# A change to a kernel

A Trainium2 kernel in raw Bass. Each change is traced through the code before it is run; then its result is given, and at the end why.

## The inputs

From the reference program:

~~~python
D_MODEL = 1024
BATCH = 1
SEQ = 256
DEPTH = 1
HEAD_DIM = 64
ATTN_GROUPS = ((128, 1), (512, 4), (2048, 16))
N_GROUPS = len(ATTN_GROUPS)
ATTN_HEADS_PER_GROUP = 4
ATTN_GROUP_WIDTH = ATTN_HEADS_PER_GROUP * HEAD_DIM
Q_BLOCK = 128
ROPE_THETA = 10000.0
RWKV_HEADS = 8
RWKV_WIDTH = RWKV_HEADS * HEAD_DIM
DECAY_LORA = 32
ICLR_LORA = 32
GATE_LORA = 96
RWKV_GN_EPS = 64e-5
D_FF = 4 * D_MODEL
PLE_DIM = 256
NORM_EPS = 1e-6
ATTN_QKV_COLS = 3 * N_GROUPS * ATTN_GROUP_WIDTH
RWKV_SPLITS = (RWKV_WIDTH, 2 * RWKV_WIDTH, 3 * RWKV_WIDTH,
               3 * RWKV_WIDTH + DECAY_LORA, 3 * RWKV_WIDTH + DECAY_LORA + ICLR_LORA)
RWKV_COLS = 3 * RWKV_WIDTH + DECAY_LORA + ICLR_LORA + GATE_LORA
GATE_COLS = 2 * D_MODEL
IN_COLS = ATTN_QKV_COLS + RWKV_COLS + GATE_COLS
SB_HEADS = 4
DSA_HEADS = 4
NSA_HEADS = 4
BRANCH_WIDTH = 4 * HEAD_DIM
IDX_HEADS = 4
IDX_DIM = 64
DSA_TOPK = 256
CMP_LEN = 32
CMP_STRIDE = 16
CMP_HIDDEN = 128
SEL_LEN = 64
SEL_TOPN = 16
WINDOW = 512
def setup_inputs(seed=0):
    out = dict(first_inputs(seed))
    for name, value in second_inputs(seed + 1).items():
        if name != "x":
            out[name + "_2"] = value
    return out
def setup_inputs(seed=0):
    import zlib
    import numpy as np
    out = dict(_drawn_inputs(seed))
    spreads = {}
    factors = {'rwkv_k_k': 6.16,
     'rwkv_k_a': 3.393,
     'rwkv_ln_w': 3.925,
     'rwkv_ln_b': 4.059,
     'mix_post_norm': 3.843,
     'ffn_pre_norm': 4.05,
     'ffn_post_norm': 4.598,
     'ple_post_norm': 4.829,
     'norm_mix_2': 3.307,
     'cmp_pos_k_2': 8.0,
     'cmp_w1_k_2': 3.588,
     'cmp_w2_k_2': 3.198,
     'cmp_pos_v_2': 6.583,
     'norm_mem_q_2': 8.0,
     'norm_mem_kv_2': 8.0,
     'norm_ffn_2': 2.813}
    for name, (base, spread) in spreads.items():
        noise = np.random.default_rng([zlib.crc32(name.encode()), seed]).standard_normal(out[name].shape)
        drawn = base * np.exp(spread * noise) if base else spread * noise
        out[name] = __import__('jax').numpy.asarray(drawn.astype(out[name].dtype))
    for name, factor in factors.items():
        out[name] = (out[name] * factor).astype(out[name].dtype)
    return out
~~~

## The kernel

This version passes the check below. Parts that the changes do not touch are left out, as marked.

~~~python
from contextlib import ExitStack
import itertools
import math
import numpy as np
import concourse.bass as bass
from concourse import mybir
F32 = mybir.dt.float32
F32R = mybir.dt.float32r
I32 = mybir.dt.int32
ALU = mybir.AluOpType
ACT = mybir.ActivationFunctionType
AX = mybir.AxisListType.X
NEG = -1e30
TAKEN = -3e38
# ... lines 15 to 22 stand in the diff
C_CMA = C_ST + 384
C_CMM = C_CMA + 30
C_COS = C_CMM + 30
C_SIN = C_COS + 256
C_COSC = C_SIN + 256
C_SINC = C_COSC + 256
# ... lines 29 to 35 left out
def shape_constants():
    c = np.zeros((128, C_END), np.float32)
    i = np.arange(128)
    r, s = i[:, None], i[None, :]
    c[:, C_ID:C_ID + 128] = r == s
    c[:, C_SU:C_SU + 128] = r < s
    c[:, C_IU:C_IU + 128] = r <= s
# ... lines 43 to 51 stand in the diff
        if n == 0:
            c[:, C_M0:C_M0 + 64] = (r % 2 == 1) & (s[:, 0:64] == r % 64 - 1)
            c[:, C_M0 + 64:C_M0 + 128] = ((r % 2 == 0) & (s[:, 0:64] == r % 64 + 1)) | (s[:, 0:64] == r % 64)
        else:
            c[:, C_LV + 128 * (n - 1):C_LV + 128 * n] = m | (r == s)
# ... lines 57 to 65 left out
    for t in range(2):
        keep = n <= r + 128 * t
        c[:, C_CMA + 15 * t:C_CMA + 15 * (t + 1)] = np.where(keep, 0, NEG)
        c[:, C_CMM + 15 * t:C_CMM + 15 * (t + 1)] = keep
    inv = np.float32(10000.0) ** (-np.arange(0, 64, 2, dtype=np.float32) / np.float32(64))
# ... lines 71 to 80 stand in the diff
    for name, n in VEC[:-1]:
        a, o = np.asarray(inputs[name]).reshape(-1), VOFF[name]
        if name == "rwkv_mu":
# ... lines 84 to 97 left out
    def up(self, *name, by=1):
        self.n += by
        assert self.value.setdefault(name, self.n) == self.n, (self.handle, name)
        return self.handle
    def land(self, *name):
        return self.up(*name, by=16)
    def at(self, *name):
        assert self.value[name] if Count.known else True, name
        return self, self.value.get(name, 0)
Count.known = False
class Waits:
    def __init__(self, e):
        self.e, self.past = e, {}
    def wait_ge(self, count, value):
        if self.past.get(count, 0) < value:
            self.past[count] = value
            self.e.wait_ge(count.handle, value)
class Blank:
    def then_inc(self, sem, by=1):
        return self
    def wait_ge(self, sem, value):
        return self
# ... lines 120 to 141 left out
    def beside(self, main, side, lag):
        more = self.go("side", side)
        n = 0
        while self.go("main", main):
            n += 1
            if n > lag and more:
                more = self.go("side", side)
        while more:
            more = self.go("side", side)
# ... lines 151 to 192 left out
def rep(ap, n):
    return ap.unsqueeze(1).broadcast_to([ap.shape[0], n, ap.shape[1]])
def halves(bank):
    return bank.rearrange("p (a b) -> p a b", a=2)
# ... lines 197 to 206 left out
def program(nc, A, consts, vecs, pt, out):
    with ExitStack() as ctx:
        Count.known = False
        counts = []
        def count(name):
            counts.append(Count(ctx.enter_context(nc.semaphore(name))))
            return counts[-1]
        PSUM = ctx.enter_context(nc.psum_tensor("psum", [128, 8, 512], F32))
# ... lines 215 to 253 left out
        def const(off, n):
            return low[:, OC + off:OC + off + n]
# ... lines 256 to 304 left out
        qk = view3(P + 4096, 12, 256)
        vtok = view3(P + 7168, 2, 768)
        rz1 = [view3(P + 8704 + 1024 * i, 2, 256) for i in range(2)]
        rt1 = [view3(P + 9216 + 1024 * i, 2, 256) for i in range(2)]
# ... lines 309 to 338 left out
        def rope_to(n):
            return RC[:, 6:10:3, :] if n == 5 else RC[:, 10:11, :] if n == 6 else RC[:, 2 * (n - 2):2 * (n - 2) + 2, :]
# ... lines 341 to 343 left out
        rz2 = [view3(P + 23080 + 1024 * i, 2, 256) for i in range(2)]
        rt2 = [view3(P + 23592 + 1024 * i, 2, 256) for i in range(2)]
# ... lines 346 to 387 left out
        plan_2 = [([(0, 256, 0)], [128, 128]), ([(256, 256, 0)], [128, 128]), ([(768, 256, 0)], [128, 128]),
# ... lines 389 to 418 left out
        V_AT, QK_AT, GATE_AT = 7, 10, {2: 16, 3: 18, 0: 20, 1: 22}
# ... lines 420 to 424 left out
        ST = {"st1": Stream("st1", w_in, slots_1, [s for _, s in slots_1], rview3(OR + 2048 * 3, 8, 256), ulr,
# ... lines 426 to 446 left out
        gain_in = {k: count("gain_" + k) for k in ("ff", "pg", "in2", "fi")}
        slot_in = [count(f"slot_in{n}") for n in range(8)]
        ple_pe, ple_act = count("ple_pe"), count("ple_act")
        seam_pe, seam_act, seam_dve, seam_pool = [count("seam_" + n) for n in ("pe", "act", "dve", "pool")]
        head_pe = count("head_pe")
# ... lines 452 to 458 stand in the diff
        wo_pe, wo_act, wo_dve = [count("wo_" + n) for n in ("pe", "act", "dve")]
        down_pe, down_act, down_dve = [count("down_" + n) for n in ("pe", "act", "dve")]
        stick_pe, stick_act, stick_dve = [count("stick_" + n) for n in ("pe", "act", "dve")]
        dsa_pe, dsa_act, dsa_dve = [[count(f"dsa{i}_" + n) for i in range(2)] for n in ("pe", "act", "dve")]
        key_act, key_dve = count("key_act"), count("key_dve")
# ... lines 464 to 476 left out
        def sync_program(e):
# ... lines 478 to 494 left out
            def head(tag, W, slots):
                for n, s in enumerate(slots):
                    load((tag, "head", n), s, [cols(W, c0, w, 0, 8, d0, 256) for c0, w, d0 in HEAD[tag][1][n][0]], head_pe.at(tag, n))
# ... lines 498 to 569 left out
        def tensor_program(e, turns):
# ... lines 571 to 573 left out
            def bank(b):
                for event in free[b]:
                    q.wait_ge(*event)
                return PSUM[:, b, :]
# ... lines 578 to 595 left out
            def turn_parts(tag, i, x, made):
                for b in range(2):
                    q.wait_ge(*made(i, b))
# ... lines 599 to 605 left out
            def seam(tag, i, at_once=False):
                yield
                if at_once:
                    for _ in turn(tag, i, XN):
                        pass
                    yield
# ... lines 612 to 623 stand in the diff
                    for n in range(slots):
                        if i == 0:
                            q.wait_ge(*landed(tag, "head", n))
                            bank(banks[n])
                        w3 = slot3(held(tag, "head", n), 8, 256)
# ... lines 629 to 645 left out
            def feature_chunk(st, j, b, widths, freed, late):
# ... lines 647 to 649 left out
                for h, m in enumerate(widths):
# ... lines 651 to 666 left out
                    if h + 1 == len(widths):
                        t.then_inc(main_pe.up(st.tag, j, 1), 1)
# ... lines 669 to 672 left out
            def wide_chunk(st, j, b, freed):
# ... lines 674 to 676 left out
                for h in range(2):
# ... lines 678 to 687 left out
                    if h == 1:
                        t.then_inc(main_pe.up(st.tag, j, 1), 1)
# ... lines 690 to 693 left out
            def token_range(st, j0, n, w, freed, late):
                nk = 8 // n
                banks = [next(pg), next(pg)]
                for s in range(n):
                    j = j0 + s
                    hi, lo_ = st.hi3(j), rslot3(held(st.tag, j), *st.shape(j)[0:2])
                    for i in range(2):
                        a = slice(128 * i, 128 * i + 128)
                        if s == 0:
                            bank(banks[i])
                        for kk in range(nk):
                            k = nk * s + kk
                            q.wait_ge(*parted(st.tag, j, kk < nk // 2))
                            t = mm3(PSUM[:, banks[i], 0:w], (st.uh[:, k, a], st.ul[:, k, a]), (hi[:, kk, 0:w], lo_[:, kk, 0:w]),
                                    k == 0, k == 7)
                            if kk == nk - 1:
                                t.then_inc(main_pe.up(st.tag, j, i), 1)
                            if kk % 2 == 1:
                                if (s, i, kk) == (0, 0, 1):
                                    late()
                                yield
                        if s == n - 1:
                            free[banks[i]] = freed(i)
# ... lines 717 to 800 left out
            def nothing(*_):
# ... lines 802 to 820 left out
            st1 = ST["st1"]
            for s in range(3):
                turns.alone(feature_chunk(st1, s, next(pg), plan_z[s][1], z_read(s), nothing))
            q.wait_ge(*const_in.at("const"))
            def qkv():
                for s in range(3, 7):
                    yield from feature_chunk(st1, s, next(pg), plan_z[s][1], z_read(s), nothing)
# ... lines 828 to 840 stand in the diff
                    b = next(rw_bank)
                    p = bank(b)
                    for j in range(2):
# ... lines 844 to 1138 left out
            def attention():
                yield
                yield
                for i in range(2):
                    for hh in range(2):
# ... lines 1144 to 1148 left out
                        q.wait_ge(*rope_dve.at("qk", 5, "sum"))
# ... lines 1150 to 1187 left out
                        q.wait_ge(*main_act.at("v", 1, 1))
# ... lines 1189 to 1243 left out
            turns.beside(ff_in("ff"), seam("ff", 1, True), 2)
            down_first("dn1")
            turns.beside(down_second("dn1", lambda i, n: [seam_dve.at("pg", i, "pt", n), seam_act.at("pg", i, "ps", n)]), seam_gate(0), 2)
# ... lines 1247 to 1263 stand in the diff
            def gates_main():
                for r in range(6):
                    yield from token_range(st2, 7 + 2 * r, 2, 512, lambda i, r=r: [main_act.at("g2", r, i)], nothing)
# ... lines 1267 to 1269 left out
            def stick():
                bs = [next(pa2) for _ in range(3)]
                p0, p1 = [bank(b) for b in bs[:2]], bank(bs[2])
                q.wait_ge(*main_act.at("qa", 1))
# ... lines 1274 to 1314 left out
                for i in range(2):
                    q.wait_ge(*main_act.at("vt2", i))
# ... lines 1317 to 1328 left out
            def scores(done, name, i, qc, kc_, W, freed):
# ... lines 1330 to 1332 left out
                q.wait_ge(*rope_pool.at("in2", 5))
# ... lines 1334 to 1353 left out
            def dsa(i):
# ... lines 1355 to 1367 left out
                q.wait_ge(*main_dve.at("vt2", 1))
# ... lines 1369 to 1561 left out
        def scalar_program(e, turns):
            q = Waits(e)
            pa, pg = itertools.cycle((2, 3, 4)), itertools.cycle((0, 1))
            def bank(b):
                return PSUM[:, b, :]
# ... lines 1567 to 1570 left out
            def copy(o, a):
                return e.activation(o, a, ACT.Copy)
            def square(tag, i, src, dst):
                act(dst, src, ACT.Square, accum=norm_ss[tag, i][:, 3:4]).then_inc(seam_act.up(tag, i, "ns"), 1)
            def halves_square(tag, i, made):
                for n in range(2):
                    q.wait_ge(*seam_dve.at(tag, i, made, n))
# ... lines 1578 to 1588 left out
            def split(st, j, parts=(0, 1)):
# ... lines 1590 to 1594 left out
                if j >= 2:
                    q.wait_ge(*main_pe.at(st.tag, j - 2, 1))
                for h in parts:
                    r = slice(nk // 2 * h, nk // 2 * (h + 1))
                    copy(hi[:, r, 0:w], whole[:, r, 0:w]).then_inc(split_act.up(st.tag, j, h), 1)
            def split_u(st, i):
# ... lines 1601 to 1603 left out
                copy(st.uh[:, :, a], uT[:, :, a]).then_inc(split_act.up(st.tag, "u", i), 1)
            head_of = {"st1": "x", "ff": "ff", "st2": "in2", "fn": "fn"}
            def head(tag, st, read):
                slots, plan = HEAD[tag]
                apart = st.both is not None
                for i in range(2):
                    for n in range(slots):
                        for _ in plan[n][1]:
                            yield
                        if i == 0 and n == slots - 1 and apart:
                            split_u(st, 0)
                            if tag == "fn":
                                split(st, 0)
                        if i == 1:
                            if n == 0:
                                if not apart:
                                    split_u(st, 0)
                                split_u(st, 1)
                                if tag == "ff":
                                    split(st, 0)
                            q.wait_ge(*head_pe.at(tag, n))
                            if n == 0 and not apart:
                                split(st, 0)
                            read(n)
            def feature_chunk(st, j, widths, read):
                steps = 1 + len(widths)
                for n in range(steps):
                    if n < 2:
                        split(st, j + 1, (n,))
                    yield
                q.wait_ge(*main_pe.at(st.tag, j, 1))
                read()
                yield
            def token_range(st, j0, n, read):
                nk = 8 // n
                banks = [next(pg), next(pg)]
                for s in range(n):
                    for i in range(2):
                        for r in range(nk // 2):
                            if i == 0 and r < 2:
                                split(st, j0 + s + 1, (r,))
                            yield
                        if s == n - 1:
                            q.wait_ge(*main_pe.at(st.tag, j0 + s, i))
                            read(i, bank(banks[i]))
            def split_wo(tag, n, *events):
# ... lines 1650 to 1653 left out
                for h in range(2):
                    c = slice(1024 * h, 1024 * h + 1024)
                    copy(hi[:, c], whole[:, c]).then_inc(wo_act.up(tag, "hi", n, h), 1)
            def split_down(tag, k, hid_at, last):
# ... lines 1658 to 1664 left out
                copy(rview(base, 1024), slot(held(tag, k // 2))[:, 1024 * (k % 2):1024 * (k % 2) + 1024]).then_inc(down_act.up(tag, "wh", k), 1)
                q.wait_ge(*hid_at(k))
                copy(rview(base + 1024, 256), hid[:, k, :]).then_inc(down_act.up(tag, "ah", k), 1)
# ... lines 1668 to 1670 left out
            e.dma_start(const(0, 128), consts[:, 0:128]).then_inc(id_in.land("id"), 16)
# ... lines 1672 to 1677 left out
            def ple_read(n, i):
                q.wait_ge(*ple_pe.at(i, n))
                copy(pE[:, i, 512 * n:512 * n + 512], bank(2 + (2 * n + i) % 3)).then_inc(ple_act.up(i, n), 1)
# ... lines 1681 to 1683 left out
            st1 = ST["st1"]
# ... lines 1685 to 1691 left out
            e.dma_start(const(128, C_END - 128), consts[:, 128:C_END]).then_inc(const_in.land("const"), 16)
# ... lines 1693 to 1695 left out
            def z_read(s, b):
                pieces = [(64, 0, 1), (96, 1, 1)] if s == 0 else [(128, 0, 2)]
                q.wait_ge(*init_pool.at("zs", s % 2))
# ... lines 1699 to 1701 left out
                for n, (p, j, m) in enumerate(pieces):
                    z = halves(bank(b))[0:p, j:j + m, :]
                    copy(ZS[s % 2][0:p, j:j + m, 1:257], z).then_inc(z_act.up(s, n, "z"), 1)
# ... lines 1705 to 1707 left out
                            .then_inc(z_act.up(s, n) if h + 1 == m else z_act.up(s, n, "t"), 1)
            for s in range(3):
                b = next(pg)
# ... lines 1711 to 1718 stand in the diff
                    yield from feature_chunk(st1, s, plan_z[s][1], lambda: z_read(s, b))
                def read_v(r, w):
                    return lambda i, p: copy(vtok[:, i, 512 * r:512 * r + w], p[:, 0:w]).then_inc(main_act.up("v", r, i), 1)
                yield from token_range(st1, V_AT, 2, read_v(0, 512))
                yield from token_range(st1, V_AT + 2, 1, read_v(1, 256))
# ... lines 1724 to 1726 left out
            def gate(r):
                def read(i, p):
                    if r < 2:
                        q.wait_ge(*rw_pe.at("X21"))
                    act(gates_sb[:, i, 512 * r:512 * r + 512], p, ACT.Tanh, scale=0.5).then_inc(main_act.up("g1", r, i), 1)
                yield from token_range(st1, GATE_AT[r], 2, read)
# ... lines 1733 to 1736 left out
            def rwkv():
# ... lines 1738 to 1750 left out
                for h in range(2):
                    p = bank(next(rw_bank))
                    q.wait_ge(*rw_pe.at("g", h))
                    copy(G4[:, 512 * h:512 * h + 512], p).then_inc(rw_act.up("g", h), 1)
# ... lines 1755 to 1774 left out
                for i in range(2):
                    p = bank(next(rw_bank))
                    q.wait_ge(*rw_pe.at("vt", i))
                    copy(VT[:, i, :], p).then_inc(rw_act.up("vt", i), 1)
                    yield
                next(rw_bank), next(rw_bank)
                def eye(name, i, x):
                    copy(h8(x), rep(const(C_D64 + 64, 64), 8)).then_inc(rw_act.up("eye", name, i), 1)
# ... lines 1783 to 1794 left out
                def turned():
                    q.wait_ge(*z_dve.at(z_last(6)))
                    for n in range(2):
                        p = bank(next(rw_bank))
                        q.wait_ge(*rw_pe.at("bk", n))
                        copy(BK[:, n, :], p).then_inc(rw_act.up("bk", n), 1)
                        yield
                def normed(i, p):
# ... lines 1803 to 1806 left out
                    copy(Y, p).then_inc(rw_act.up("y", i), 1)
# ... lines 1808 to 1826 left out
                def chain():
                    for lv in range(1, 6):
# ... lines 1829 to 1831 left out
                        for i in range(2):
                            oA, oB = bank(next(rw_bank)), bank(next(rw_bank))
                            q.wait_ge(*rw_pe.at("X", i, lv, 0))
                            if lv < 5:
                                copy(XA[i], oA).then_inc(rw_act.up("x", i, lv, 0), 1)
                                q.wait_ge(*rw_pe.at("X", i, lv, 1))
                                copy(XB[i], oB).then_inc(rw_act.up("x", i, lv, 1), 1)
                            else:
                                q.wait_ge(*rw_pe.at("X", i, lv, 1))
                                copy(XB[i][lower], oB[lower]).then_inc(rw_act.up("x", i, lv, 1), 1)
                                copy(XA[i][lower], oA[lower]).then_inc(rw_act.up("xa", i), 1)
                                copy(UA[i][upper], oA[upper]).then_inc(rw_act.up("x", i, lv, 0), 1)
# ... lines 1844 to 1848 left out
                    for i in range(2):
                        copy(XB[i][upper], o[half_rows[i]]).then_inc(rw_act.up("x21", i), 1)
# ... lines 1851 to 1955 left out
            def seam(tag, i, banks):
                for n in range(2):
                    q.wait_ge(*wo_pe.at("wo1", "y", i, n))
                    post_square(tag, i, n, bank(banks[n]))
                halves_square(tag, i, "h")
                for _ in range(3):
                    yield
# ... lines 1963 to 2013 left out
            def seam_ple(i, banks):
                for b in range(2):
                    q.wait_ge(*wo_pe.at("pg", "t", i, b))
                def gate(n):
                    q.wait_ge(*wo_pe.at("pg", "y", i, n))
                    act(half_of(XN, i, n), bank(banks[n]), ACT.Sigmoid).then_inc(seam_act.up("in2", i, "sg", n), 1)
# ... lines 2020 to 2034 left out
            st2 = ST["st2"]
            def read2(n, b):
                if n < 2:
                    copy(QA[:, 2 * n:2 * n + 2, :], halves(bank(b))).then_inc(main_act.up("qa", n), 1)
                else:
                    m = 1 if n == 6 else 2
                    rope_read("in2", n, m, b, rz2[n % 2][:, 0:m, :])
# ... lines 2042 to 2257 left out
        def vector_program(e, turns):
            q = Waits(e)
            pa, pg = itertools.cycle((2, 3, 4)), itertools.cycle((0, 1))
            def bank(b):
                return PSUM[:, b, :]
# ... lines 2263 to 2267 left out
            def norm(tag, i, src, dst):
# ... lines 2269 to 2279 left out
                for n in range(2):
                    c = slice(512 * n, 512 * n + 512)
                    ts(dst[:, c], src[:, c], rs, None, ALU.mult, None).then_inc(seam_dve.up(tag, i, "xn", n), 1)
            def nothing(*_):
# ... lines 2284 to 2341 left out
            def head(tag, st, read, late):
                slots, plan = HEAD[tag]
                apart = st.both is not None
                for i in range(2):
                    for n in range(slots):
                        for _ in plan[n][1]:
                            yield
                        if i == 1:
                            late(n)
                            if n == 0 and tag == "fn":
                                split(st, 0)
                                split_u(st, tag, 0)
                                split_u(st, tag, 1)
                            elif n == 0:
                                split_u(st, tag, 1 if apart else 0)
                                split(st, 0)
                            if n == slots - 1 and not apart:
                                split_u(st, tag, 1)
                            read(n)
            def feature_chunk(st, j, widths, read, late):
                late()
                for n in range(1 + len(widths)):
                    yield
                    if n < 2:
                        split(st, j + 1, (n,))
                read()
                yield
            def token_range(st, j0, n, read, late):
                nk = 8 // n
                banks = [next(pg), next(pg)]
                for s in range(n):
                    for i in range(2):
                        for r in range(nk // 2):
                            if (s, i, r) == (0, 0, 0):
                                late()
                            if (i, r) in ((0, 1), (1, 0)):
                                split(st, j0 + s + 1, (i,))
                            yield
                        if s == n - 1:
                            read(i, bank(banks[i]))
# ... lines 2382 to 2387 left out
            def split_down(tag, k):
# ... lines 2389 to 2391 left out
                q.wait_ge(*down_act.at(tag, "wh", k))
                tt(rview(OR + 2048 * n + 1024 * (k % 2), 1024), slot(n)[:, 1024 * (k % 2):1024 * (k % 2) + 1024],
                   rview(base, 1024).bitcast(F32), ALU.subtract).then_inc(down_dve.up(tag, "wl", k), 1)
# ... lines 2395 to 2403 stand in the diff
            ts(omka, vec("rwkv_k_a", 0, 4), -1.0, 1.0, ALU.mult, ALU.add).then_inc(init_dve.up("omka"), 1)
            ts(ommu, vec("rwkv_mu", 0, 14), -1.0, 1.0, ALU.mult, ALU.add).then_inc(init_dve.up("ommu"), 1)
            st1 = ST["st1"]
# ... lines 2407 to 2418 left out
                            ALU.mult, ALU.add).then_inc(z_dve.up(c), 1)
            for s in range(3):
                next(pg)
# ... lines 2422 to 2433 stand in the diff
                for s in range(3, 7):
                    next(pg)
                    yield from feature_chunk(st1, s, plan_z[s][1], lambda: z_read(s), nothing)
                yield from token_range(st1, V_AT, 2, nothing, nothing)
# ... lines 2438 to 2444 stand in the diff
                for r in (2, 3, 0, 1):
                    yield from gate(r, (lambda: rotate1(5)) if r == 2 else nothing)
            rw_bank = itertools.cycle((4, 5, 6, 7))
            def rwkv():
# ... lines 2449 to 2555 left out
                def strict():
# ... lines 2557 to 2560 left out
                    for i in range(2):
                        for p in range(2):
                            o = bank(next(rw_bank))
                            q.wait_ge(*rw_pe.at("LS", i, p))
                            e.copy_predicated(LS4[i][:, :, p, :], rep(below, 4).bitcast(I32), quarters(o[:, 0:256])).then_inc(rw_dve.up("ls", i, p), 1)
# ... lines 2566 to 2568 left out
                    for i in range(2):
                        q.wait_ge(*rw_dve.at("ls", i, 1))
                        for g, (x, r, w) in enumerate(((XA[i], lower, upper), (XB[i], upper, lower))):
                            tt(h8(x[w]), h8(LS[i][r]), rep(first_sup[r], 8), ALU.mult).then_inc(rw_dve.up("xu", i, g), 1)
                    yield
                def received(i):
                    for p in range(2):
                        o = bank(next(rw_bank))
                        q.wait_ge(*rw_pe.at("LR", i, p))
                        tt(LR4[:, :, p, :], quarters(o), rep(const(C_IU, 128), 4), ALU.mult).then_inc(rw_dve.up("LR", i, p), 1)
                def keyed(i, h):
                    msk = const(C_SU, 256).unsqueeze(1).broadcast_to([128, 2, 256])
                    for p in range(2):
                        o = bank(next(rw_bank))
                        q.wait_ge(*rw_pe.at("M", i, p, h))
                        tt(halves(MN[p][:, 512 * h:512 * h + 512]), halves(o), msk, ALU.mult).then_inc(rw_dve.up("M", i, p, h), 1)
# ... lines 2585 to 2612 left out
                        e.tensor_copy(TL[i][lower], o[half_rows[1 - i]]).then_inc(rw_dve.up("S", i), 1)
# ... lines 2614 to 2724 left out
            def up(tag, events, read, ring=pg):
                for i in range(2):
                    for n in range(2):
                        p = bank(next(ring))
                        q.wait_ge(*up_pe.at(tag, i, n))
                        for event in events:
                            q.wait_ge(*event)
                        read(i, n, p)
                        yield
# ... lines 2734 to 2756 left out
            def seam(tag, i):
                q.wait_ge(*xr_in.at("xr"))
                post_norm(tag, i, {n: bank((0, 2, 1, 3)[2 * i + n]) for n in range(i, 2)}, H, xr)
                norm(tag, i, H[:, i, :], XN[:, i, :])
                if i == 0:
                    gained(tag, 1, 0, bank(1))
                yield
                yield from turn(tag, i, "ffn_pre_norm", uT)
                if i == 1:
                    split_u(ST[tag], tag, 0)
# ... lines 2767 to 2771 left out
            def relu2(n, b):
                q.wait_ge(*main_act.at("ff", n))
                tt(hid1[:, 2 * n:2 * n + 2, :], halves(bank(b)), rl[n % 2], ALU.mult).then_inc(main_dve.up("ff", n), 1)
            def sums(tag, n, b):
                if n >= 2:
                    q.wait_ge(*main_dve.at(tag, n - 2))
                q.wait_ge(*main_act.at(tag, n, "x"))
                tt(rl[n % 2], PSUM[:, b:b + 2, 0:256], rh[n % 2], ALU.add).then_inc(main_dve.up(tag, n, "x"), 1)
            def relu2_wide(n, b):
                sums("ff", n, b)
                q.wait_ge(*main_dve.at("ff", n, "x"))
                stt(hid1[:, 2 * n:2 * n + 2, :], rl[n % 2], 0.0, rl[n % 2], ALU.max, ALU.mult).then_inc(main_dve.up("ff", n), 1)
            def swiglu_wide(n, b):
                if n < 22:
                    sums("fn", n, b)
                if n - 1 > HEAD["fn"][0]:
                    m = n - 1
                    s, x = sl[m % 2], rl[m % 2]
                    q.wait_ge(*main_act.at("fn", m))
                    tt(s, s, x[:, 0, :], ALU.mult).then_inc(main_dve.up("fn", m, "a"), 1)
                    q.wait_ge(*main_dve.at("fn", m, "a"))
                    tt(hid2[:, m, :], s, x[:, 1, :], ALU.mult).then_inc(main_dve.up("fn", m), 1)
            def swiglu(n, b):
                p, s = bank(b), sl[n % 2]
                q.wait_ge(*main_act.at("fn", n))
                tt(s, s, p[:, 0:256], ALU.mult).then_inc(main_dve.up("fn", n, "a"), 1)
                q.wait_ge(*main_dve.at("fn", n, "a"))
                tt(hid2[:, n, :], s, p[:, 256:512], ALU.mult).then_inc(main_dve.up("fn", n), 1)
# ... lines 2800 to 2849 left out
                yield
                yield from turn("in2", i, "norm_mix_2", uT)
            turns.beside(block(), seam_ple(0), 9)
# ... lines 2853 to 2859 stand in the diff
                    q.wait_ge(*rope_pool.at("in2", 5))
                    for m, half in enumerate(half_rows):
                        e.tensor_copy(RC[half, 8, :], RC[half_rows[0], 9, :]).then_inc(key_dve.up(m), 1)
                    q.wait_ge(*key_dve.at(1))
                    e.tensor_copy(RC[half_rows[0], 9, :], RC[half_rows[1], 9, :]).then_inc(key_dve.up(2), 1)
                q.wait_ge(*main_act.at("vt2", i))
                for d in range(2):
                    e.tensor_copy(vt[:, i, 256:640].rearrange("p (n d v) -> p n d v", n=3, d=2)[:, :, d, :],
                                  p[:, 256:448].rearrange("p (n v) -> p n v", n=3)).then_inc(main_dve.up("vt2", i, d), 1)
                ts(g12[:, 12 * i:12 * i + 12], g12[:, 12 * i:12 * i + 12], 0.5, 0.5, ALU.mult, ALU.add).then_inc(main_dve.up("vt2", i, "g"), 1)
# ... lines 2870 to 2877 stand in the diff
            def read_up2(b):
                def read(i, n, p):
                    m, g = half_of(mt2, i, n), half_of(gate2[b], i, n)
# ... lines 2881 to 2911 left out
            def stick():
# ... lines 2913 to 2927 left out
                for hp in range(2):
# ... lines 2929 to 2931 left out
                    tt(z4[:, hs, 0:256], z4[:, hs, 0:256], halves(p), ALU.subtract).then_inc(stick_dve.up("w", hp, 0), 1)
# ... lines 2933 to 2947 left out
            def scaled(done_a, done_d, name, E, W, den, rden, gate):
# ... lines 2949 to 2951 left out
                if gate is not None:
                    tt(rden, rden, gate, ALU.mult).then_inc(done_d.up(name[2], "g"), 1)
# ... lines 2954 to 2959 left out
            def dsa(i):
# ... lines 2961 to 2968 left out
                for j in range(2):
                    q.wait_ge(*main_dve.at("vt2", j))
# ... lines 2971 to 3179 left out
        def gpsimd_program(e, turns):
            q = Waits(e)
            tt = e.tensor_tensor
            def root(tag, i, name, made, at):
                rs = norm_ss[tag, i][:, at:at + 1]
                q.wait_ge(*seam_dve.at(tag, i, made))
                tt(rs, rs, mh, ALU.pow).then_inc(seam_pool.up(tag, i, name), 1)
            def head(tag, st, read, late):
                slots, plan = HEAD[tag]
                for i in range(2):
                    for n in range(slots):
                        for _ in plan[n][1]:
                            yield
                        if i == 1:
                            late(n)
                            read(n)
            def feature_chunk(st, j, widths, read, late):
                late()
                for _ in range(2 * len(widths) - 1):
                    yield
                if len(widths) == 1:
                    yield
                read()
                yield
            def token_range(st, j0, n, late):
                nk = 8 // n
                for s in range(n):
                    for i in range(2):
                        for r in range(nk // 2):
# ... lines 3209 to 3220 stand in the diff
                    yield
            def nothing(*_):
                pass
# ... lines 3224 to 3228 left out
            for b in range(2):
                e.memset(ZS[b][:, :, 0:1], 0.0).then_inc(init_pool.up("zs", b), 1)
            for _ in range(2):
                turns.alone(steps(2))
            st1 = ST["st1"]
            for s in range(3):
                turns.alone(feature_chunk(st1, s, plan_z[s][1], nothing, nothing))
            q.wait_ge(*const_in.at("const"))
# ... lines 3237 to 3243 left out
            def gate(r, late):
                yield from token_range(st1, GATE_AT[r], 2, late)
# ... lines 3246 to 3290 left out
            def seam(tag, i, post, more=3):
                if post:
                    root(tag, i, "pr", "pm", 2)
                root(tag, i, "nr", "nm", 4)
                yield from steps(3)
# ... lines 3296 to 3307 left out
                yield from steps(3)
            turns.beside(ff_in("ff"), seam("ff", 1, True), 2)
            turns.beside(steps(4), seam_gate(0), 2)
# ... lines 3311 to 3327 stand in the diff
            def gates_main():
                for r in range(6):
                    yield from token_range(st2, 7 + 2 * r, 2, nothing)
# ... lines 3331 to 3333 left out
            def nsa_keys():
# ... lines 3335 to 3337 left out
                q.wait_ge(*rope_pool.at("in2", 6))
# ... lines 3339 to 3387 left out
        for f, turns in zip((gpsimd_program, scalar_program, tensor_program, vector_program), logs):
            f(Blank(), turns)
        for turns in logs:
# ... lines 3391 to 3437 left out
~~~

## The check

Each version is built for the chip and then run in the instruction-level simulator with its race detector on. The run must end, and the outputs must be finite and agree with the reference within bounds. A version can fail by a data race, a semaphore race, a deadlock, NaN or inf, wrong values, a read of memory that it has not written, or a refusal by the build. The simulator fills memory that was never written with NaN and refuses most reads of bytes that still belong to an earlier tile.

## Change 1, to the kernel above

~~~diff
--- before.py
+++ after.py
@@ -15,8 +15,8 @@
 EPS = 1e-6
 GN_EPS = 64e-5
 S0 = math.exp(-0.5)
-C_ID, C_SU, C_IU, C_LI, C_ONE, C_BLK, C_ROT, C_M0, C_D64 = [128 * i for i in range(9)]
-C_LV = 128 * 9
+C_ID, C_SU, C_IU, C_LI, C_ONE, C_BLK, C_M0, C_D64 = [128 * i for i in range(8)]
+C_LV = 128 * 8
 C_MA = C_LV + 768
 C_CA = C_MA + 768
 C_ST = C_CA + 256
@@ -43,9 +43,6 @@
     c[:, C_LI:C_LI + 128] = r >= s
     c[:, C_ONE:C_ONE + 128] = 1
     c[:, C_BLK:C_BLK + 128] = r // 64 == s // 64
-    same = r // 64 == s // 64
-    c[:, C_ROT:C_ROT + 128] = (same & (r % 64 < 32) & (s % 64 == r % 64 + 32)) * 1.0 \
-        - (same & (r % 64 >= 32) & (s % 64 == r % 64 - 32)) * 1.0
     for n in range(7):
         b = 1 << n
         m = (r // (2 * b) == s // (2 * b)) & (r // b % 2 == 1) & (s // b % 2 == 0)
@@ -71,10 +68,10 @@
     ang = (np.arange(256, dtype=np.float32)[None, :] * inv[:, None]).astype(np.float32)
     cos, sin = np.cos(ang), np.sin(ang)
     c[:, C_COS:C_COS + 256] = np.tile(cos, (4, 1))
-    c[:, C_SIN:C_SIN + 256] = np.tile(sin, (4, 1))
+    c[:, C_SIN:C_SIN + 256] = np.tile(np.concatenate([-sin, sin]), (2, 1))
     c[0:64, C_COSC:C_COSC + 256] = np.tile(cos, (2, 1))
     c[64:128, C_COSC:C_COSC + 256] = 1
-    c[0:64, C_SINC:C_SINC + 256] = np.tile(sin, (2, 1))
+    c[0:64, C_SINC:C_SINC + 256] = np.concatenate([-sin, sin])
     return c
 def vectors(inputs):
     v = np.zeros((128, 128), np.float32)
@@ -452,7 +449,7 @@
         z_act, z_dve, z_pool = count("z_act"), count("z_dve"), count("z_pool")
         split_act, split_dve = count("split_act"), count("split_dve")
         main_pe, main_act, main_dve, main_pool = [count("main_" + n) for n in ("pe", "act", "dve", "pool")]
-        rope_pe, rope_act, rope_dve, rope_pool = [count("rope_" + n) for n in ("pe", "act", "dve", "pool")]
+        rope_act, rope_dve, rope_pool = [count("rope_" + n) for n in ("act", "dve", "pool")]
         rw_pe, rw_act, rw_dve, rw_pool = [count("rwkv_" + n) for n in ("pe", "act", "dve", "pool")]
         at_pe, at_act, at_dve = [count("attn_" + n) for n in ("pe", "act", "dve")]
         up_pe, up_act, up_dve = [count("up_" + n) for n in ("pe", "act", "dve")]
@@ -612,12 +609,6 @@
                     yield
                 else:
                     yield from turn(tag, i, XN)
-            def rotate(tag, n, m, z):
-                b = 2 + n % 2 if tag == "qk" else 5 + n % 3
-                p = bank(b)
-                q.wait_ge(*rope_act.at(tag, n))
-                mm(p[:, 0:256 * m], const(C_ROT, 128), z, True, True).then_inc(rope_pe.up(tag, n), 1)
-                free[b] = [rope_dve.at(tag, n)]
             def head(tag, banks, freed, late):
                 slots, plan = HEAD[tag]
                 for i in range(2):
@@ -828,13 +819,12 @@
                 yield from token_range(st1, V_AT, 2, 512, lambda i: [main_act.at("v", 0, i)], nothing)
                 yield from token_range(st1, V_AT + 2, 1, 256, lambda i: [main_act.at("v", 1, i)], nothing)
                 for n in range(6):
-                    yield from feature_chunk(st1, QK_AT + n, next(pg), [128, 128], [rope_dve.at("qk", n, "cos")],
-                                             (lambda n=n: rotate("qk", n - 1, 2, rz1[(n - 1) % 2])) if n else nothing)
+                    yield from feature_chunk(st1, QK_AT + n, next(pg), [128, 128], [rope_act.at("qk", n)], nothing)
             def gate(r, late):
                 yield from token_range(st1, GATE_AT[r], 2, 512, lambda i: [main_act.at("g1", r, i)], late)
             def gates():
                 for r in (2, 3, 0, 1):
-                    yield from gate(r, (lambda: rotate("qk", 5, 2, rz1[1])) if r == 2 else nothing)
+                    yield from gate(r, nothing)
             rw_bank = itertools.cycle((4, 5, 6, 7))
             def rwkv():
                 def product(name, h, l, r, freed):
@@ -1247,17 +1237,13 @@
             turns.beside(block("pg", 0, (0, 2)), seam_gate(1), 8)
             turns.beside(block("pg", 1, (1, 3)), seam("in2", 0), 9)
             st2 = ST["st2"]
-            def rotate2(n):
-                if n >= 2:
-                    m = 1 if n == 6 else 2
-                    rotate("in2", n, m, rz2[n % 2][:, 0:m, :])
             def read2(n):
                 return [main_act.at("qa", n) if n < 2 else rope_act.at("in2", n)]
-            turns.beside(head("in2", (0, 2), read2, lambda n: rotate2(n - 1)), seam("in2", 1, True), 3)
+            turns.beside(head("in2", (0, 2), read2, nothing), seam("in2", 1, True), 3)
             def main_b():
                 for n in range(2, 7):
-                    yield from feature_chunk(st2, n - 2, next(pg), plan_2[n][1], read2(n), lambda n=n: rotate2(n - 1))
-                yield from token_range(st2, 5, 2, 464, lambda i: [main_act.at("vt2", i), main_dve.at("vt2", i)], lambda: rotate2(6))
+                    yield from feature_chunk(st2, n - 2, next(pg), plan_2[n][1], read2(n), nothing)
+                yield from token_range(st2, 5, 2, 464, lambda i: [main_act.at("vt2", i), main_dve.at("vt2", i)], nothing)
             turns.alone(main_b())
             pa2 = itertools.cycle((2, 3, 4))
             ups = [up3(0, 2, itertools.cycle((5, 0, 1))), up3(1, 2, itertools.cycle((0, 1, 5))), up3(2, 2, itertools.cycle((5, 3, 4, 1)))]
@@ -1711,8 +1697,12 @@
                 turns.alone(feature_chunk(st1, s, plan_z[s][1], lambda: z_read(s, b)))
             def rope_read(tag, n, m, b, zs):
                 if n >= (2 if tag == "qk" else 4):
-                    q.wait_ge(*(rope_pe.at(tag, n - 2) if tag == "qk" else rope_pool.at(tag, n - 2)))
-                copy(zs, halves(bank(b))[:, 0:m, :]).then_inc(rope_act.up(tag, n), 1)
+                    q.wait_ge(*rope_dve.at(tag, n - 2))
+                q.wait_ge(*rope_dve.at(tag, n, "cos"))
+                z = halves(bank(b))
+                for p in range(4):
+                    t = copy(zs[32 * p:32 * p + 32, 0:m, :], z[32 * (p ^ 1):32 * (p ^ 1) + 32, 0:m, :])
+                t.then_inc(rope_act.up(tag, n), 1)
             def qkv():
                 for s in range(3, 7):
                     b = next(pg)
@@ -2395,9 +2385,12 @@
                 q.wait_ge(*down_act.at(tag, "ah", k))
                 tt(rview(P + 11776 + 256 * k, 256), hid[:, k, :], rview(base + 1024, 256).bitcast(F32), ALU.subtract) \
                     .then_inc(down_dve.up(tag, "al", k), 1)
-            def rotate(tag, n, m, dst, sin):
-                q.wait_ge(*rope_pe.at(tag, n))
-                tt(dst, halves(bank(2 + n % 2 if tag == "qk" else 5 + n % 3))[:, 0:m, :], rep(sin, m), ALU.mult).then_inc(rope_dve.up(tag, n), 1)
+            def cosines(tag, n, m, b, t1, cos, made):
+                q.wait_ge(*made)
+                tt(t1, halves(bank(b))[:, 0:m, :], rep(cos, m), ALU.mult).then_inc(rope_dve.up(tag, n, "cos"), 1)
+            def rotate(tag, n, m, zs, dst, sin):
+                q.wait_ge(*rope_act.at(tag, n))
+                tt(dst, zs, rep(sin, m), ALU.mult).then_inc(rope_dve.up(tag, n), 1)
             for i in range(2):
                 norm("x", i, x_sb[:, i, :], xn[:, i, :])
             q.wait_ge(*vec_in.at("vec"))
@@ -2422,12 +2415,9 @@
                 turns.alone(feature_chunk(st1, s, plan_z[s][1], lambda: z_read(s), nothing))
             q.wait_ge(*const_in.at("const"))
             e.tensor_copy(identb, ident).then_inc(init_dve.up("idb"), 1)
-            def cosines(n, b):
-                q.wait_ge(*rope_act.at("qk", n))
-                tt(rt1[n % 2], halves(bank(b)), rep(const(C_COS, 256), 2), ALU.mult).then_inc(rope_dve.up("qk", n, "cos"), 1)
             def rotate1(n):
                 dst = qk[:, 2 * n:2 * n + 2, :]
-                rotate("qk", n, 2, dst, const(C_SIN, 256))
+                rotate("qk", n, 2, rz1[n % 2], dst, const(C_SIN, 256))
                 q.wait_ge(*rope_dve.at("qk", n))
                 tt(dst, dst, rt1[n % 2], ALU.add).then_inc(rope_dve.up("qk", n, "sum"), 1)
             def qkv():
@@ -2438,7 +2428,9 @@
                 yield from token_range(st1, V_AT + 2, 1, nothing, nothing)
                 for n in range(6):
                     b = next(pg)
-                    yield from feature_chunk(st1, QK_AT + n, [128, 128], lambda: cosines(n, b), (lambda n=n: rotate1(n - 1)) if n else nothing)
+                    yield from feature_chunk(st1, QK_AT + n, [128, 128],
+                                             lambda: cosines("qk", n, 2, b, rt1[n % 2], const(C_COS, 256), main_pe.at("st1", QK_AT + n, 1)),
+                                             (lambda n=n: rotate1(n - 1)) if n else nothing)
             def gate(r, late):
                 yield from token_range(st1, GATE_AT[r], 2, nothing, late)
             def gates():
@@ -2853,7 +2845,13 @@
             st2 = ST["st2"]
             def rotate2(n):
                 if n >= 2:
-                    rotate("in2", n, 1 if n == 6 else 2, rope_to(n), const(C_SINC if n == 6 else C_SIN, 256))
+                    m = 1 if n == 6 else 2
+                    rotate("in2", n, m, rz2[n % 2][:, 0:m, :], rope_to(n), const(C_SINC if n == 6 else C_SIN, 256))
+            def cosines2(n, b):
+                m = 1 if n == 6 else 2
+                if n >= 4:
+                    q.wait_ge(*rope_pool.at("in2", n - 2))
+                cosines("in2", n, m, b, rt2[n % 2][:, 0:m, :], const(C_COSC if n == 6 else C_COS, 256), main_pe.at("st2", n - 2, 1))
             turns.beside(head("in2", st2, nothing, lambda n: rotate2(n - 1)), seam_ple(1), 3)
             def read_vt(i, p):
                 if i == 0:
@@ -2870,8 +2868,8 @@
                 ts(wsc[:, 4 * i:4 * i + 4], p[:, 460:464], 0.0625, None, ALU.mult, None).then_inc(main_dve.up("vt2", i), 1)
             def main_b():
                 for n in range(2, 7):
-                    next(pg)
-                    yield from feature_chunk(st2, n - 2, plan_2[n][1], nothing, lambda: rotate2(n - 1))
+                    b = next(pg)
+                    yield from feature_chunk(st2, n - 2, plan_2[n][1], lambda: cosines2(n, b), lambda: rotate2(n - 1))
                 yield from token_range(st2, 5, 2, read_vt, lambda: rotate2(6))
             turns.alone(main_b())
             pa2 = itertools.cycle((2, 3, 4))
@@ -3209,12 +3207,8 @@
                             if (s, i, r) == (0, 0, 0):
                                 late()
                             yield
-            def rope(tag, n, m, zs, t1, cos):
-                q.wait_ge(*rope_act.at(tag, n))
-                tt(t1, zs, rep(cos, m), ALU.mult).then_inc(rope_pool.up(tag, n, "cos"), 1)
             def rotate(tag, n, dst, t1):
                 q.wait_ge(*rope_dve.at(tag, n))
-                q.wait_ge(*rope_pool.at(tag, n, "cos"))
                 tt(dst, dst, t1, ALU.add).then_inc(rope_pool.up(tag, n), 1)
             def steps(n):
                 for _ in range(n):
@@ -3311,17 +3305,13 @@
             turns.beside(steps(11), seam_gate(1), 8)
             turns.beside(steps(11), seam("in2", 0, True), 9)
             st2 = ST["st2"]
-            def first2(n):
-                if n >= 2:
-                    m = 1 if n == 6 else 2
-                    rope("in2", n, m, rz2[n % 2][:, 0:m, :], rt2[n % 2][:, 0:m, :], const(C_COSC if n == 6 else C_COS, 256))
             def second2(n):
                 if n >= 2:
                     rotate("in2", n, rope_to(n), rt2[n % 2][:, 0:1 if n == 6 else 2, :])
-            turns.beside(head("in2", st2, first2, lambda n: second2(n - 1)), seam("in2", 1, True), 3)
+            turns.beside(head("in2", st2, nothing, lambda n: second2(n - 1)), seam("in2", 1, True), 3)
             def main_b():
                 for n in range(2, 7):
-                    yield from feature_chunk(st2, n - 2, plan_2[n][1], lambda: first2(n), lambda: second2(n - 1))
+                    yield from feature_chunk(st2, n - 2, plan_2[n][1], nothing, lambda: second2(n - 1))
                 yield from token_range(st2, 5, 2, lambda: second2(6))
             turns.alone(main_b())
             ups = [steps(4) for _ in range(3)]
~~~

### Trace

1. The hunks in order.
- Constant names: C_ROT goes, C_M0, C_D64 and C_LV move down by 128 columns.
- shape_constants: the C_ROT block goes.
- C_SIN and C_SINC become signed, with -sin on the first 32 rows of each 64.
- Semaphore rope_pe goes.
- PE: rotate goes (PSUM banks 2, 3 for "qk" and 5 to 7 for "in2"); free[b] for a qk chunk becomes rope_act ("qk", n); the late calls become nothing.
- ACT: rope_read writes zs (rz1 or rz2) by four 32-partition copies with neighbouring blocks swapped, after two rope_dve waits.
- DVE: cosines reads the main PSUM bank and writes rt1 or rt2; rotate reads zs instead of PSUM; main_b keeps b from next(pg).
- Pool: rope and first2 go; rotate loses one wait.

2. Constant layout. The list has eight names, ID, SU, IU, LI, ONE, BLK, M0, D64, for range(8), so D64 is 896 and C_LV is 1024, with no gap. SU and IU stay adjacent, so `const(C_SU, 256)` still covers both. Loads go by C_END, whose definition is left out, but everything printed is derived by addition. The space shrinks. No printed line still names C_ROT.

3. Arithmetic. The old matrix had +1 at (r, r+32) for r%64 < 32 and -1 at (r, r-32) otherwise. With C_ROT as lhsT, out[s] = -z[s+32] in a first half and z[s-32] in a second half. The new zs block p holds z block p^1: block 0 takes 1, 1 takes 0, 2 takes 3, 3 takes 2. The table multiplies by -sin on blocks 0 and 2 and +sin on 1 and 3, which is the same product. `sin` is 32x256, the concatenation is 64x256, and tiling by 2 gives 128 rows. For C_SINC rows 0 to 63 get the 64-row array and rows 64 to 127 stay zero, with C_COSC equal to 1 there, so those rows pass through unchanged. The signs close.

4. Legality of the ACT copies. Input starts are 32, 0, 96, 64 in PSUM; output starts are 0, 32, 64, 96 in SBUF; each covers 32 partitions of shape [32, m, 256]. Dim 0 carries the partitions, as the Trainium skill's SBUF page requires. The kernel already moves data between partition blocks on ACT: `copy(XB[i][upper], o[half_rows[i]])`. ScalarE may read PSUM. DVE's cosines takes one PSUM input and one SBUF constant; its rotate takes two SBUF inputs, both starting at partition 0, so the two-quadrant hang does not arise. These close.

5. Does the one increment, on the fourth copy, cover the first three? The instructions sit on one ACT queue. The Trainium skill's PSUM and TensorE pages call ScalarE strict FIFO and say an attached update fires on completion of its instruction. The consumers wait on the fourth copy's completion. No copy reads another's output, so the read-after-write warning for the same engine is not touched. FIFO is stated for the queue, and the skill does not spell out completion of earlier ACT writes separately; this is the thinnest support in the change.

6. Who reads the bank when? For qk chunk n, PE raises main_pe ("st1", 10+n, 1) through `main_pe.up(st.tag, j, 1)`. DVE waits on exactly that name, reads bank b into rt1[n%2], and raises ("qk", n, "cos"). ACT waits main_pe, then `q.wait_ge(*rope_dve.at(tag, n, "cos"))`, so ACT and DVE never read the bank together. PE frees the bank at rope_act ("qk", n), which follows the DVE read through that wait. No bank conflict remains.

7. Trips for qk, rope_dve counted from the group's start. DVE order is cos0=1, cos needs no rotate before it; then rot0=2, sum0=3, cos1=4, rot1=5, sum1=6, cos2=7, up to cos5=16, rot5=17, sum5=18.
- n=0: ACT waits 1, writes rz1[0].
- n=2: ACT waits rot0=2 (the last reader of rz1[0]), then 7.
- n=5: ACT waits rot3=11, then 16; DVE's rotate1(5) runs in the first gate's late call after rope_act 5.
rt1[n%2] is rewritten by DVE after its own sum n-2, which DVE's wait for rot n-1 inside `rotate1(n-1)` covers. All increments of rope_dve come from DVE, so no wait can be met by another engine.

8. Can ACT and DVE now block each other? ACT's read n needs cos n; cos n needs main_pe n and preceding DVE work. That work includes rotate1(n-1), which needs rope_act n-1, already issued on ACT. PE's chunk n needs its bank, last freed by rope_act n-2. Splits for chunk j+1 are issued before the read of j on both engines: ACT in steps 0 and 1, DVE before `read()`. The main cycle does not close on itself.

9. Does the interleaved work turn step 8 into a cycle? ACT's chunk yields 3 times for two widths, then reads; DVE's yields 3 times, then reads; they stay on equal turns. A DVE side step before cos n that waited on an ACT side step issued after read n would block. The lines that pair qkv with its companion are left out, so the exact offsets cannot be formed. ACT already waited on main_pe, itself fed by earlier DVE splits, so the new wait tightens an existing dependence by about one chunk. For "in2" the run is `turns.alone(main_b())`, with no companion.

10. The in2 trips. HEAD for in2 has banks (0, 2), two slots, so n=0, 1 only; the removed first2 did nothing there. In main_b, n=2 uses st2 chunk 0.
- n=2: DVE waits main_pe ("st2", 0, 1), writes rt2[0]; ACT copies; rotate2(2) runs at the start of chunk 3, then Pool's second2(2) adds rt2[0].
- n=4: cosines2 waits rope_pool ("in2", 2), the last reader of rt2[0]; ACT waits rope_dve ("in2", 2), the last reader of rz2[0].
- n=6: m=1, slices [:, 0:1, :], DVE waits rope_pool 4; rotate2(6) runs in token_range.
Pool's missing "cos" wait is covered: rope_dve n follows rope_act n, which follows cos n, and both are on DVE's one counter in that order. Pool reads rt2 only after it.

11. Does DVE's pg agree with PE's? The old main_b drew five times and discarded the values, then token_range drew two and read_vt really read them, from the banks that PE filled. The phase therefore was already correct at all seven draws. The lambda closes over b and n, but each chunk is consumed before the next trip rebinds them.

12. Removed PE use of banks 2, 3, 5, 6, 7: their free entries now keep the preceding event, and rotate itself had called bank(b) on it, so the next user waits for that true last reader. The first write of rt2, now by DVE, no longer follows rope_act n, only main_pe chunk 0, which depends on the second token block's normalised, transposed input. What else lies at P+23592 earlier is left out. Later users that wait on rope_pool 6 still get rz2's last read, since Pool's add follows rope_dve 6. rz1's last reader is now DVE's rotate 5, before sum5.

13. Weighing. The riskiest new access is DVE and ACT both reading one PSUM bank; the ("cos") wait closes it, and the rope_act free covers both reads for PE. Signs, buffer reuse and bank phase close. Left over are the unseen interleaving of step 9, the single increment of step 5 and the unseen overlay under rt2. None shows a failure in the printed lines, so the forecast is a pass.

Verdict before the run: it passes the check (chance of passing: 80 in 100).

### Result

The version passed the check. It also gave the right result on a Trainium2 chip.

## Why change 1 passed

A near version failed with a data race:

~~~text
PsumBankConflict: PSUM bank conflict (core 0): DVE READ(psum) and the earlier Activation READ(psum) both use PSUM bank 1, partitions 0-31, and nothing orders them: the earlier instruction is Activation instruction #94 and engine DVE is only synchronized with Activation instructions through #92.
Prior Instruction I-600 : ACT Activation out=[dt.float32@mid_set+385536:[[11776, 32], [1, 512]]] in=[dt.float32@psum_set+512:[[4096, 32], [1, 512]], 0, 1, 0] func=ActivationFunctionType.Copy 
[cut]
~~~

From that version to this one:

~~~diff
--- before.py
+++ after.py
@@ -820,5 +820,5 @@
                 yield from token_range(st1, V_AT + 2, 1, 256, lambda i: [main_act.at("v", 1, i)], nothing)
                 for n in range(6):
-                    yield from feature_chunk(st1, QK_AT + n, next(pg), [128, 128], [rope_act.at("qk", n), rope_dve.at("qk", n, "cos")], nothing)
+                    yield from feature_chunk(st1, QK_AT + n, next(pg), [128, 128], [rope_act.at("qk", n)], nothing)
             def gate(r, late):
                 yield from token_range(st1, GATE_AT[r], 2, 512, lambda i: [main_act.at("g1", r, i)], late)
@@ -1239,5 +1239,5 @@
             st2 = ST["st2"]
             def read2(n):
-                return [main_act.at("qa", n)] if n < 2 else [rope_act.at("in2", n), rope_dve.at("in2", n, "cos")]
+                return [main_act.at("qa", n) if n < 2 else rope_act.at("in2", n)]
             turns.beside(head("in2", (0, 2), read2, nothing), seam("in2", 1, True), 3)
             def main_b():
@@ -1699,4 +1699,5 @@
                 if n >= (2 if tag == "qk" else 4):
                     q.wait_ge(*rope_dve.at(tag, n - 2))
+                q.wait_ge(*rope_dve.at(tag, n, "cos"))
                 z = halves(bank(b))
                 for p in range(4):
~~~

The riskiest point is the pair of reads of each chunk's PSUM bank. DVE multiplies it by the cosines in `cosines`, while ACT copies it in four 32-partition pieces in `rope_read`. Both start from the same `main_pe` event, so that event orders neither against the other.

What keeps it right is `q.wait_ge(*rope_dve.at(tag, n, "cos"))`. ACT's four copies begin only after DVE's read has completed. `rope_act` on the last copy then stands for both readers, so PE may free the bank on `[rope_act.at("qk", n)]` alone.

The near version lacked that wait and freed the bank on two events, which protects PE's next write but not reader against reader. Its message names a DVE read and an ACT read of bank 1, partitions 0-31. The ACT instruction is a 512-element Copy of input partitions 0-31, which fits p=1 of the four copies. Its output offset, 385536 = 32 x 11776 + 8704, is partition 32, column 8704, which fits `rz1[0]` at `P + 8704` if that tensor starts at P, so it is likely of an even "qk" chunk; the DVE instruction and the chunk are not printed.

The rule is in the Trainium skill's PSUM page, which counts reads against reads in one bank and quadrant as a collision; the message applies the same rule. The near version on a chip: not run. This version gave the right result there.

The trace in hindsight. Step 6 decided it, naming the very wait that the near version lacked. Step 7's counts hold on recount: cos5 is 16, rot5 is 17, sum5 is 18, and rot3 is 11. Step 9 left the companion's interleaving open, and step 12 the earlier use of the bytes under rt2; both rested on left-out lines. Step 10's count of two slots was inferred from the banks `(0, 2)`, since `HEAD` is left out. The simulator pass settles steps 9 and 12 for the simulated run. Step 5's doubt over one increment for four copies met no complaint from the race detector, and the chip result agrees without proving the ordering.

To carry over. When a change gives a PSUM bank a second reader on another engine, check that one reader waits for the other, since a free list holding both events protects only the next writer.
